# A change to a kernel

A Trainium2 kernel in Tile. Each change is traced through the code before it is run; then its result is given, and at the end why.

## The inputs

From the reference program:

~~~python
D_MODEL = 1024
BATCH = 1
SEQ = 256
DEPTH = 2
HEAD_DIM = 64
QBLK = 128
SPARSE_QCHUNK = 32
NEG_INF = -1e30
EPS = 1e-6
NSA_HEADS = 4
CMP_BLOCK = 32
CMP_STRIDE = 16
CMP_HIDDEN = 256
SEL_BLOCK = 64
SEL_TOPK = 8
NSA_WINDOW = 512
FORCE_BONUS = 1e4
SWA_HEADS = 4
SWA_KV_HEADS = 2
SWA_WINDOW = 128
MOBA_HEADS = 4
MOBA_BLOCK = 256
MOBA_TOPK = 3
MLA_HEADS = 4
MLA_Q_RANK = 384
MLA_KV_RANK = 128
MLA_NOPE = 64
MLA_ROPE = 32
MLA_V = 64
ROPE_THETA = 10000.0
N_BRANCH = 4
BRANCH_WIDTH = 256
N_GROUPS = 4
EXPERTS_PER_GROUP = 8
N_EXPERTS = N_GROUPS * EXPERTS_PER_GROUP
TOPK_IN_GROUP = 2
D_EXPERT = 256
MOE_BLOCK = 128
QK_NSA_Q = 0
QK_NSA_KC = 1
QK_NSA_KS = 2
QK_NSA_KW = 3
QK_SWA_Q = 4
QK_SWA_K = 5
QK_MOBA_Q = 6
QK_MOBA_K = 7
QK_MLA_Q = 8
QK_MLA_K = 9
N_QK = 10
D_IN = sum(IN_SIZES)
kernel_name = 'hybrid_nsa_swa_moba_mla_hmoe_trunk'
_drawn_inputs = setup_inputs
def setup_inputs(seed: int = 0) -> dict:
    key = jax.random.key(seed)
    ks = jax.random.split(key, 24)
    f32 = jnp.float32
    L = DEPTH
    D = D_MODEL
    def nrm(k, shape, fan_in, s=1.0):
        return (s * fan_in ** -0.5) * jax.random.normal(k, shape, f32)
    def gain(k, shape):
        return 1.0 + 0.05 * jax.random.normal(k, shape, f32)
    return {
        'x': jax.random.normal(ks[0], (BATCH, SEQ, D), f32),
        'c': jax.random.normal(ks[1], (BATCH, D), f32),
        'w_ada': nrm(ks[2], (L, D, 6 * D), D, 0.5),
        'b_ada': 0.02 * jax.random.normal(ks[3], (L, 6 * D), f32),
        'norm_gain': gain(ks[4], (L, 2, D)),
        'w_in': nrm(ks[5], (L, D, D_IN), D),
        'qk_gain': gain(ks[6], (L, N_QK, HEAD_DIM)),
        'cmp_pe': 0.02 * jax.random.normal(ks[7], (L, 2, CMP_BLOCK, HEAD_DIM), f32),
        'cmp_w1': nrm(ks[8], (L, 2, CMP_BLOCK * HEAD_DIM, CMP_HIDDEN), CMP_BLOCK * HEAD_DIM),
        'cmp_w2': nrm(ks[9], (L, 2, CMP_HIDDEN, HEAD_DIM), CMP_HIDDEN),
        'swa_sinks': jax.random.normal(ks[10], (L, SWA_HEADS), f32),
        'lat_gain_q': gain(ks[11], (L, MLA_Q_RANK)),
        'lat_gain_kv': gain(ks[12], (L, MLA_KV_RANK)),
        'rope_gain': gain(ks[13], (L, 2, MLA_ROPE)),
        'w_uq': nrm(ks[14], (L, MLA_Q_RANK, MLA_HEADS * (MLA_NOPE + MLA_ROPE)), MLA_Q_RANK),
        'w_ukv': nrm(ks[15], (L, MLA_KV_RANK, MLA_HEADS * (MLA_NOPE + MLA_V)), MLA_KV_RANK),
        'w_branch': nrm(ks[16], (L, N_BRANCH, BRANCH_WIDTH, D), BRANCH_WIDTH),
        'w_out': nrm(ks[17], (L, D, D), D),
        'w_coarse': nrm(ks[18], (L, D, N_GROUPS), D),
        'b_coarse': 0.01 * jax.random.normal(ks[19], (L, N_GROUPS), f32),
        'w_fine': nrm(ks[20], (L, D, N_EXPERTS), D),
        'b_fine': 0.01 * jax.random.normal(ks[21], (L, N_EXPERTS), f32),
        'w13': nrm(ks[22], (L, N_EXPERTS, D, 2 * D_EXPERT), D),
        'w2': nrm(ks[23], (L, N_EXPERTS, D_EXPERT, D), D_EXPERT),
    }
def setup_inputs(seed=0):
    import zlib
    import numpy as np
    out = dict(_drawn_inputs(seed))
    spreads = {}
    factors = {'qk_gain': 5.55,
     'cmp_pe': 8.0,
     'swa_sinks': 14.029,
     'lat_gain_q': 8.0,
     'lat_gain_kv': 6.852,
     'rope_gain': 7.624,
     'b_coarse': 7.047,
     'b_fine': 8.0}
    for name, (base, spread) in spreads.items():
        noise = np.random.default_rng([zlib.crc32(name.encode()), seed]).standard_normal(out[name].shape)
        drawn = base * np.exp(spread * noise) if base else spread * noise
        out[name] = jnp.asarray(drawn.astype(out[name].dtype))
    for name, factor in factors.items():
        out[name] = (out[name] * factor).astype(out[name].dtype)
    return out
~~~

## The kernel

This version passes the check below. Parts that the changes do not touch are left out, as marked.

~~~python
import math
from contextlib import ExitStack
import concourse.bass as bass
import concourse.tile as tile
from concourse import mybir
from concourse.bass import ds
from concourse._compat import with_exitstack
FT = mybir.dt.float32
FR = mybir.dt.float32r
I32 = mybir.dt.int32
U32 = mybir.dt.uint32
AF = mybir.ActivationFunctionType
OP = mybir.AluOpType
AX = mybir.AxisListType
S, D, DEPTH = 256, 1024, 2
KT = D // 128
EPS = 1e-6
NE, DE = 32, 256
CAP = 64
# ... lines 20 to 22 left out
CH = [(0, 512), (512, 396), (908, 512), (1420, 512), (1932, 384), (2316, 160)]
GATE0 = 2476
C_ID, C_DM, C_DW, C_MK, C_CM, C_VIS, C_COS, C_SIN, C_TRI, C_IOTA, C_EI, C_N = (
# ... lines 26 to 58 left out
def kernel_body(ctx, tc, x_in, c_in, w_ada, b_ada, norm_gain, w_in, qk_gain, cmp_pe, cmp_w1, cmp_w2,
# ... lines 60 to 62 left out
    V, A, G, T = nc.vector, nc.scalar, nc.gpsimd, nc.tensor
    SL = _slopes()
    cst = ctx.enter_context(tc.tile_pool(name="cst", bufs=1))
# ... lines 66 to 68 left out
    def dap(t, off, ap):
        return bass.AP(tensor=t.tensor, offset=t.offset + off, ap=ap)
    TAGS = {"q4": 8, "qk": 5, "VA": 1, "VB": 1, "VC": 1, "big8": 2, "o": 2, "oT": 2, "ws": 4, "hh": 1, "hl": 1,
            "gt": 4, "sm": 24, "smb": 6, "wr": 1, "cw2": 1, "G1": 1, "G2": 1}
    def T_(tag, shape, dt=FT):
        return sb.tile(shape, dt, name=tag, tag=tag, bufs=TAGS[tag])
    def at(shape, dt=FT):
        return ps.tile(shape, dt, name="at", tag="at", bufs=4)
    def mmb():
        return ps.tile([128, 512], FT, name="mm", tag="mm", bufs=4)
    plan, tiles, free = [], {}, {"ring": NRING, "q4": 0}
    nxt = [0]
    def unit(key, *dmas, tag="ring"):
        plan.append((key, dmas, tag))
    def advance():
        while nxt[0] < len(plan):
            key, dmas, tag = plan[nxt[0]]
# ... lines 86 to 88 left out
            if tag == "ring":
                t = sb.tile([128, 2048], FT, name="ring", tag="ring", bufs=NRING)
# ... lines 91 to 95 left out
            tiles[key] = t
            nxt[0] += 1
    def done(key):
        tiles.pop(key)
        free["q4" if key[0] == "w2" else "ring"] += 1
        advance()
    DIN = w_in.shape[2]
    def plan_key(key):
# ... lines 104 to 110 stand in the diff
            unit(key, (0, 4 * n, n, dap(w_in, (l * D + hf * 512) * DIN + c0,
                                        [[DIN, 128], [128 * DIN, 4], [1, n]])))
        elif kind == "cmp":
            _, _, i, hf = key
            unit(key, (0, 2048, 256, dap(cmp_w1, ((l * 2 + i) * 2048 + hf * 1024) * 256,
                                         [[256, 128], [128 * 256, 8], [1, 256]])))
        elif kind == "mla":
            unit(key, (0, 1152, 384, dap(w_uq, l * 384 * 384, [[384, 128], [128 * 384, 3], [1, 384]])),
                 (1152, 1664, None, dap(w_ukv, l * 128 * 512, [[512, 128], [1, 512]])))
        elif kind == "br":
            unit(key, (0, 2048, 1024, dap(w_branch, (l * 4 + key[2]) * 256 * D, [[D, 128], [128 * D, 2], [1, D]])))
        elif kind == "out":
            _, _, n, hf = key
            unit(key, (0, 2048, 512, dap(w_out, (l * D + hf * 512) * D + n * 512, [[D, 128], [128 * D, 4], [1, 512]])))
        elif kind == "w13":
            _, _, e, hf = key
            unit(key, (0, 2048, 512, dap(w13, ((l * NE + e) * D + hf * 512) * 512,
                                         [[512, 128], [128 * 512, 4], [1, 512]])))
        else:
            _, _, e, k = key
            unit(key, (0, 1024, None, dap(w2, ((l * NE + e) * DE + k * 128) * D, [[D, 128], [1, D]])), tag="q4")
    x = cst.tile([128, 2, D], FT, name="x")
    K = cst.tile([128, C_N], FT, name="K")
    crow = cst.tile([8, 128], FT, name="crow")
    A.dma_start(crow, dap(c_in, 0, [[128, 8], [1, 128]]))
    nc.sync.dma_start(K[:, :128], consts[:, :128])
    bada = cst.tile([12 * DEPTH, 512], FT, name="bada")
    A.dma_start(bada, dap(b_ada, 0, [[512, 12 * DEPTH], [1, 512]]))
    prow, wr, cw2 = {}, {}, {}
    def load_rows(l, eng):
        t = T_("smb", [R_N, 128])
        eng.dma_start(t[R_NORM:R_NORM + 16], dap(norm_gain, l * 2 * D, [[128, 16], [1, 128]]))
        eng.dma_start(t[R_QK:R_QK + 10].rearrange("p (a b) -> p a b", a=2),
                      dap(qk_gain, l * 640, [[64, 10], [0, 2], [1, 64]]))
        eng.dma_start(t[R_LQ:R_LQ + 3], dap(lat_gain_q, l * 384, [[128, 3], [1, 128]]))
        eng.dma_start(t[R_LKV:R_LKV + 1], dap(lat_gain_kv, l * 128, [[128, 1], [1, 128]]))
        eng.dma_start(t[R_PE:R_PE + 32], dap(cmp_pe, l * 4096, [[128, 32], [1, 128]]))
        prow[l] = t
    def load_weights(l):
        wr[l] = T_("wr", [128, KT, 40])
        G.memset(wr[l][:, :, 4:8], 0.0)
        G.dma_start(wr[l][:, :, 0:4], dap(w_coarse, l * D * 4, [[4, 128], [512, KT], [1, 4]]))
        G.dma_start(wr[l][:, :, 8:40], dap(w_fine, l * D * 32, [[32, 128], [4096, KT], [1, 32]]))
        cw2[l] = T_("cw2", [128, 2, 2, 64])
        G.dma_start(cw2[l], dap(cmp_w2, l * 2 * 256 * 64, [[64, 128], [16384, 2], [8192, 2], [1, 64]]))
    load_rows(0, A)
    rgain, sink, rb = [], [], []
    def load_rest():
        for l in range(DEPTH):
            t = cst.tile([128, 2, 32], FT, name=f"rgain{l}")
            G.dma_start(t, dap(rope_gain, l * 64, [[0, 128], [32, 2], [1, 32]]))
            rgain.append(t)
            t = cst.tile([128, 4], FT, name=f"sink{l}")
            G.dma_start(t, dap(swa_sinks, l * 4, [[0, 128], [1, 4]]))
            sink.append(t)
            t = cst.tile([128, 40], FT, name=f"rb{l}")
            G.memset(t[:, 4:8], -1e30)
            G.dma_start(t[:, 0:4], dap(b_coarse, l * 4, [[0, 128], [1, 4]]))
            G.dma_start(t[:, 8:40], dap(b_fine, l * 32, [[0, 128], [1, 32]]))
            rb.append(t)
        load_rows(1, G)
    ID = K[:, C_ID:C_ID + 128]
    one = cst.tile([128, 1], FT, name="one")
    V.memset(one, 1.0)
    ones = one.to_broadcast([128, 128])
    prm, prs, mlg, nsink = [], [], [], []
    def params(l):
        p = at([128, R_N])
        T.transpose(p, prow[l], ID[0:R_N, 0:R_N])
        t = cst.tile([128, R_N], FT, name=f"prm{l}")
        V.tensor_copy(t, p)
        prm.append(t)
        s = cst.tile([128, 10], FT, name=f"prs{l}")
        V.tensor_scalar(s, t[:, R_QK:R_QK + 10], 0.125, None, op0=OP.mult)
        prs.append(s)
        m = cst.tile([128, 2], FT, name=f"mlg{l}")
# ... lines 187 to 189 left out
        mlg.append(m)
    def sinks(l):
        n = cst.tile([128, 4], FT, name=f"nsink{l}")
        V.tensor_scalar(n, sink[l], -1.0, None, op0=OP.mult)
        nsink.append(n)
    def sm(n):
        return T_("sm", [128, n])
    def rsqrt(ss, n, inv, eng=None):
        v, y, t, u = sm(n), sm(n), sm(n), sm(n)
        E = eng or G
        E.tensor_scalar(v, ss, inv, EPS, op0=OP.mult, op1=OP.add)
        E.tensor_scalar(y.bitcast(I32), v.bitcast(I32), -0.5, float(0x5F3759DF), op0=OP.mult, op1=OP.add)
# ... lines 202 to 218 left out
    cs = cst.tile([128, KT], FT, name="cs")
    def silu_c():
        c = at([128, 8])
        T.transpose(c, crow, ID[0:8, 0:8])
        th, u = sm(8), sm(8)
        A.activation(th, c, AF.Tanh, scale=0.5)
# ... lines 225 to 243 stand in the diff
            A.activation(st["r"], st["p"], AF.Copy)
        def cols():
# ... lines 246 to 286 stand in the diff
        j = T_("gt", [128, 512])
        A.activation(j, eng_in, AF.Square, accum_out=ss[:, 2 * n + t:2 * n + t + 1])
    def rstd_of(ss):
        s2 = sm(2)
        V.tensor_tensor(s2, ss[:, 0:2], ss[:, 2:4], op=OP.add)
        return rsqrt(s2, 2, 1.0 / D, V)
    def transpose_bank(src, q):
        p = at([128, 2, 256])
        for i in range(2):
            for t in range(2):
                kt = 2 * q + i
                T.transpose(p[:, i, 128 * t:128 * t + 128], src[:, t, 128 * kt:128 * kt + 128], ID)
        return p
    def split(hi, lo, src):
        A.activation(hi, src, AF.Copy)
        V.tensor_tensor(lo, src, hi, op=OP.subtract)
    H = {}
    def gemm_units(l, c, n, fin):
        st = {}
        def spl(k):
            w = tiles[("in", l, c, k // 4)][:, (k % 4) * n:(k % 4) * n + n]
            st[k] = T_("ws", [128, 2, 512], FR)
            split(st[k][:, 0, :n], st[k][:, 1, :n], w)
            if k % 4 == 3:
                done(("in", l, c, k // 4))
        def mm(k):
            if k == 0:
                st["p"] = [mmb(), mmb()]
            w = st.pop(k)
            hh, hl = H["hh"], H["hl"]
            for i, (a, b) in enumerate(((hh, 0), (hl, 0), (hh, 1))):
                for t in range(2):
                    T.matmul(st["p"][t][:, :n], a[:, k, 128 * t:128 * t + 128], w[:, b, :n],
                             start=k == 0 and i == 0, stop=k == KT - 1 and i == 2)
            if k == KT - 1:
                fin(st["p"])
        return [(lambda k=k: spl(k), lambda k=k: mm(k), ("in", l, c, k // 4)) for k in range(KT)]
    R, VV, GL = {}, {}, {}
    def chunk_fin(c):
        def f(p):
            def cp(dst, src):
                A.activation(dst, src, AF.Copy)
            if c < 4:
                R[c] = T_("q4", [128, 2, 512])
            for t in range(2):
# ... lines 332 to 337 left out
                elif c == 1:
# ... lines 339 to 343 left out
                    A.activation(GL["t"][:, t], q[:, 128:140], AF.Tanh, scale=0.5)
                elif c == 2:
# ... lines 346 to 350 left out
                elif c == 3:
# ... lines 352 to 355 left out
                elif c == 4:
# ... lines 357 to 366 left out
    def gate_units(l, b, h):
        st = {}
        def fin(p):
            st["t"] = []
            for t in range(2):
                g = T_("gt", [128, 512])
                A.activation(g, p[t], AF.Tanh, scale=0.5)
                st["t"].append(g)
        def proj(t):
            w = tiles[("br", l, b)]
            p = mmb()
            for k in range(2):
                T.matmul(p, OT[b][:, k, 128 * t:128 * t + 128], w[:, k * D + 512 * h:k * D + 512 * h + 512],
                         start=k == 0, stop=k == 1)
            g = st["t"][t]
            dst = H["mixed"][:, t, 512 * h:512 * h + 512]
# ... lines 383 to 391 left out
    def out_units(l):
        st = {"w": {}}
        def mixed_t(f):
            a, b = T_("q4", [128, 4, 256], FR), T_("q4", [128, 4, 256], FR)
            for q in range(2):
                p = transpose_bank(H["mixed"], 2 * f + q)
                split(a[:, 2 * q:2 * q + 2], b[:, 2 * q:2 * q + 2], p)
# ... lines 399 to 404 stand in the diff
                done(("out", l, n, f))
        def mm(f, n, k):
            if f == 0 and k == 0:
                st["acc", n] = [mmb(), mmb()]
            w = st["w"].pop((f, n, k))
            hi, lo = st["m", f]
            for j, (a, b) in enumerate(((hi, 0), (lo, 0), (hi, 1))):
                for t in range(2):
# ... lines 413 to 422 stand in the diff
                u[f] += [(lambda f=f, n=n, k=k: spl(f, n, k), lambda f=f, n=n, k=k: mm(f, n, k), ("out", l, n, f))
                         for k in range(4)]
        m = [(None, lambda f=f: mixed_t(f), None) for f in range(2)]
        return m, u
    def prep(raw, n, groups):
# ... lines 428 to 432 left out
        ss = sm(2 * n)
        V.tensor_reduce(ss.rearrange("p (t h) -> p t h", t=2), sq.rearrange("p t (h d) -> p t h d", d=64),
                        axis=AX.X, op=OP.add)
# ... lines 436 to 438 left out
        for col, heads, copies, dst in groups:
            h0 = col // 64
            for t in range(2):
                o = xn[:, t, dst:dst + 64 * heads * copies].rearrange("p (h c d) -> p h c d", c=copies, d=64)
                i = r4[:, t, h0:h0 + heads, None, :].to_broadcast([128, heads, copies, 64])
                s = y[:, t, h0:h0 + heads, None, None].to_broadcast([128, heads, copies, 64])
# ... lines 445 to 447 left out
    def pairs(xn, col, n, dst, gain):
        p = at([128, 2, 256])
        for i in range(n):
            for t in range(2):
                T.transpose(p[:, i, 128 * t:128 * t + 128], xn[:, t, col + 128 * i:col + 128 * i + 128], ID)
        V.tensor_scalar(dst, p[:, 0:n], gain, None, op0=OP.mult)
    def scores(qf, kf, j):
        p0, p1 = at([128, 2, 128]), at([128, 2, 256])
# ... lines 456 to 460 left out
    def biased(p, j, slopes, table):
# ... lines 462 to 464 left out
        if slopes is None:
            mk = tab[:, None, 0:128].to_broadcast([128, 2, 128])
# ... lines 467 to 475 left out
        m = sm(4)
        m3 = m.rearrange("p (t i) -> p t i", t=2)
        V.tensor_reduce(m3[:, 0], s[:, :, 0:128], axis=AX.X, op=OP.max, negate=True)
        V.tensor_reduce(m3[:, 1], s[:, :, 128:384], axis=AX.X, op=OP.max, negate=True)
        return s, m3
    def exps(s, m3, j, sinks):
        su = sm(4)
        su3 = su.rearrange("p (t i) -> p t i", t=2)
        es = None
        if sinks is not None:
            V.tensor_tensor(m3, m3, sinks[1][:, None, j:4:2].to_broadcast([128, 2, 2]), op=OP.min)
            es = sm(4)
            G.tensor_tensor(es.rearrange("p (t i) -> p t i", t=2), m3,
                            sinks[0][:, None, j:4:2].to_broadcast([128, 2, 2]), op=OP.add)
        for i in range(2):
            A.activation(s[:, i, 0:128], s[:, i, 0:128], AF.Exp, bias=m3[:, 0, i:i + 1], accum_out=su3[:, 0, i:i + 1])
            A.activation(s[:, i, 128:384], s[:, i, 128:384], AF.Exp, bias=m3[:, 1, i:i + 1],
# ... lines 493 to 518 left out
    def attend(qf, kf, vf, slopes, table, oall, gate=None, sinks=None, add=False):
        st = [{}, {}]
# ... lines 521 to 574 left out
    def g_nsa(l):
# ... lines 576 to 603 left out
        X = T_("q4", [128, 2, 16, 32])
# ... lines 605 to 628 left out
        A.activation(th, hid, AF.Tanh, scale=0.5)
        yield
        V.scalar_tensor_tensor(th, th, 1.0, hid, op0=OP.add, op1=OP.mult)
# ... lines 632 to 678 left out
        cm = K[:, C_CM:C_CM + 64].rearrange("p (t n) -> p t n", t=2)
# ... lines 680 to 685 left out
        V.tensor_tensor(s, s, b32(m), op=OP.subtract)
# ... lines 687 to 709 left out
        V.tensor_tensor(tmp, o2, bc(rcc), op=OP.mult)
        G.tensor_tensor(oa, oa, tmp, op=OP.add)
# ... lines 712 to 743 left out
    def g_mla(l):
# ... lines 745 to 781 left out
        for t in range(2):
            p = at([128, 384])
            for k in range(3):
                T.matmul(p, cT[:, k, 128 * t:128 * t + 128], w[:, 384 * k:384 * k + 384], start=k == 0, stop=k == 2)
            p2 = at([128, 512])
            T.matmul(p2, cT[:, 3, 128 * t:128 * t + 128], w[:, 1152:1664], start=True, stop=True)
            A.activation(q[:, t], p, AF.Copy)
            A.activation(kv[:, t], p2, AF.Copy)
# ... lines 790 to 795 left out
        ss = sm(24)
# ... lines 797 to 800 left out
        V.tensor_reduce(s3[:, 0], sq4[:, :, :, 0:64], axis=AX.X, op=OP.add)
        V.tensor_reduce(s3[:, 1], sq4[:, :, :, 64:96], axis=AX.X, op=OP.add)
# ... lines 803 to 805 left out
        V.tensor_reduce(s3[:, 2], sk, axis=AX.X, op=OP.add)
# ... lines 807 to 811 left out
        V.tensor_tensor(rot[:, :, 0:4], q4[:, :, :, 64:96], y[:, 1, :, :, None].to_broadcast([128, 2, 4, 32]),
                        op=OP.mult)
        for t in range(2):
            G.tensor_tensor(rot[:, t, 0:4], rot[:, t, 0:4], rgain[l][:, 0, None, :].to_broadcast([128, 4, 32]),
                            op=OP.mult)
            G.tensor_tensor(rot[:, t, 4], rot[:, t, 4], rgain[l][:, 1], op=OP.mult)
        V.tensor_tensor(f[:, 0, :, :, 0:64], q4[:, :, :, 0:64], y[:, 0, :, :, None].to_broadcast([128, 2, 4, 64]),
                        op=OP.mult)
        V.tensor_tensor(f[:, 1, :, :, 0:64], kv4[:, :, :, 0:64], y[:, 2, :, :, None].to_broadcast([128, 2, 4, 64]),
                        op=OP.mult)
        yield
        for t in range(2):
            co = K[:, C_COS + 16 * t:C_COS + 16 * t + 16][:, None, :].to_broadcast([128, 5, 16])
            si = K[:, C_SIN + 16 * t:C_SIN + 16 * t + 16][:, None, :].to_broadcast([128, 5, 16])
# ... lines 826 to 832 left out
        V.tensor_tensor(ro[:, :, :, 0:16], ro[:, :, :, 0:16], tm[:, :, :, 0:16], op=OP.subtract)
        V.tensor_tensor(ro[:, :, :, 16:32], ro[:, :, :, 16:32], tm[:, :, :, 16:32], op=OP.add)
        V.tensor_copy(f[:, 0, :, :, 64:96], ro[:, :, 0:4])
        V.tensor_copy(f[:, 1, :, :, 64:96], ro[:, :, 4:5].to_broadcast([128, 2, 4, 32]))
        yield
        qk = []
        for i in range(2):
            for hp in range(2):
                p = at([96, 2, 256])
                for j in range(2):
                    for t in range(2):
                        T.transpose(p[:, j, 128 * t:128 * t + 128], f[:, i, t, 2 * hp + j], ID)
                d = T_("qk", [96, 2, 256])
                V.tensor_scalar(d, p, mlg[l][0:96, i:i + 1], None, op0=OP.mult)
                qk.append(d)
                yield
        od = T_("o", [128, 2, 4, 64])
        yield from attend(lambda h: qk[h // 2][:, h % 2], lambda h: qk[2 + h // 2][:, h % 2],
                          lambda h, k: kv4[:, k, h, 64:128], None, C_MK, od)
        yield from o_transposed(od, 3)
    AHEAD = 3
# ... lines 854 to 864 stand in the diff
                base += gemm_units(l, o[1], CH[o[1]][1], chunk_fin(o[1]))
            else:
                base += gate_units(l, o[1], o[2])
            if o == ("g", 3, 0):
                cut = len(base)
        every = len(base) / len(ada)
        fill, n = gemm_units(l, 0, CH[0][1], chunk_fin(0)), 0
        if l + 1 < DEPTH:
            base.insert(30, (None, lambda: params(l + 1), None))
        for i, b in enumerate(base):
            fill.append(b)
            if i == cut + 2:
                fill.append(m[0])
            while n < len(ada) and i + 1 >= (n + 1) * every * 0.97:
# ... lines 879 to 885 stand in the diff
        seen = set()
        def add(key):
            if key is not None and key not in seen:
                seen.add(key)
                plan_key(key)
# ... lines 891 to 896 stand in the diff
                    for j in range(2):
                        for k in range(2):
# ... lines 899 to 904 stand in the diff
                        add(("w13", l, 2 * p + e, hf))
                for k in range(2):
                    for e in range(2):
                        add(("w2", l, 2 * p + e, k))
    def mixers(l):
        fill = fills[l]
        pos = {"s": 0, "m": 0}
        def splits():
            while pos["s"] < len(fill) and pos["s"] < pos["m"] + AHEAD + 1:
                s = fill[pos["s"]]
# ... lines 915 to 919 left out
        def step():
            splits()
            m = fill[pos["m"]]
# ... lines 923 to 925 left out
            elif pos["s"] <= pos["m"] or (m[0] is None and m[2] is not None and m[2] not in tiles):
# ... lines 927 to 929 left out
            pos["m"] += 1
            pos["s"] = max(pos["s"], pos["m"])
            return True
        free["q4"] = 0
        rs = rstd_of(H["ss"])
# ... lines 935 to 940 stand in the diff
        A.activation(xn[:, 1], x[:, 1], AF.Copy, scale=rs[:, 1:2])
        H["hh"] = T_("hh", [128, KT, 256], FR)
        H["hl"] = T_("hl", [128, KT, 256], FR)
        a, b = MOD[l, "A1"], MOD[l, "sh1"]
        for q in range(4):
            p = transpose_bank(xn, q)
            h = T_("gt", [128, 2, 256])
            for i in range(2):
                kt = 2 * q + i
                V.tensor_scalar(h[:, i], p[:, i], a[:, kt:kt + 1], b[:, kt:kt + 1], op0=OP.mult, op1=OP.add)
            split(H["hh"][:, 2 * q:2 * q + 2], H["hl"][:, 2 * q:2 * q + 2], h)
        R.clear()
        OT.clear()
        H["mixed"] = T_("big8", [128, 2, D])
# ... lines 955 to 960 left out
        while pos["m"] < len(fill) or alive:
# ... lines 962 to 966 left out
                    advance()
            while pos["m"] < len(fill) and (credit >= 1 or not alive):
                if not step():
                    assert alive, fill[pos["m"]]
                    break
# ... lines 972 to 1009 stand in the diff
            for t in range(2):
                V.max(m[:, t], v[:, t])
            for t in range(2):
                V.max_index(i[:, t], m[:, t], v[:, t])
        mc, ic, gi = T_("sm", [128, 2, 8]), T_("sm", [128, 2, 8], U32), sm(2)
        top(L[:, :, 0:8], mc, ic)
        V.tensor_copy(gi, ic[:, :, 0])
        ng = T_("sm", [128, 2, 4])
        V.tensor_tensor(ng, ei[:, None, 0:4].to_broadcast([128, 2, 4]), gi[:, :, None].to_broadcast([128, 2, 4]),
# ... lines 1019 to 1021 left out
        V.scalar_tensor_tensor(lm4, ng[:, :, :, None].to_broadcast([128, 2, 4, 8]), -1e30, lf, op0=OP.mult, op1=OP.add)
        m2, i2, fi = T_("sm", [128, 2, 8]), T_("sm", [128, 2, 8], U32), sm(4)
        top(lm, m2, i2)
        fi3 = fi.rearrange("p (t i) -> p t i", t=2)
        V.tensor_copy(fi3, i2[:, :, 0:2])
        o12 = T_("smb", [128, 2, 2, 32])
        V.tensor_tensor(o12, ei[:, None, None, :].to_broadcast([128, 2, 2, 32]),
# ... lines 1029 to 1034 stand in the diff
        T.matmul(p[:, 1], ones, oh[:, 0], start=True, stop=False)
# ... lines 1036 to 1041 stand in the diff
        A.activation(ec, ec, AF.Exp)
        A.activation(e2, e2, AF.Exp)
        V.scalar_tensor_tensor(rk, p[:, 0:2], 1.0, oh, op0=OP.add, op1=OP.mult)
# ... lines 1045 to 1050 stand in the diff
            w3 = w1.rearrange("p (t i) -> p t i", t=2)
            V.reciprocal(w3[:, :, 0], den)
            V.tensor_scalar(w3[:, :, 0], w3[:, :, 0], 0.5, None, op0=OP.mult)
# ... lines 1054 to 1066 stand in the diff
        for t in range(2):
            V.tensor_tensor(sel[:, t], iota[:, None, :].to_broadcast([128, n, 64]),
                            rks[:, t, :, None].to_broadcast([128, n, 64]), op=OP.is_equal)
        return sel
    def selection_t(sel, n):
        p = at([128, n // 2, 256])
        for i in range(n // 2):
            for t in range(2):
                T.transpose(p[:, i, 128 * t:128 * t + 128],
                            sel[:, t, 2 * i:2 * i + 2].rearrange("p e s -> p (e s)").bitcast(FT), ID)
        st = T_("qk", [128, n // 2, 256], FR)
        A.activation(st, p, AF.Copy)
        return st
    def slot_weights(sel, ws, n):
        p = at([128, n // 2])
        for i in range(n):
            for t in range(2):
                T.matmul(p[64 * (i % 2):64 * (i % 2) + 64, i // 2:i // 2 + 1], sel[:, t, i].bitcast(FT),
                         ws[:, t, i:i + 1], start=t == 0, stop=t == 1)
        w = sm(n // 2)
        V.tensor_copy(w, p)
        return w
    def gather_bank(l, sel, n, q, xg, eng):
        m = 64 * n
        p = at([128, 2, m])
        for i in range(2):
            kt = 2 * q + i
            c = 0
            for t in range(2):
                for src in (H["hh"], H["hl"]):
                    T.matmul(p[:, i], src[:, t, 128 * kt:128 * kt + 128], sel[:, t].rearrange("p e s -> p (e s)"),
                             start=c == 0, stop=c == 3)
                    c += 1
        for i in range(2):
            kt = 2 * q + i
            a, b = MOD[l, "A2"][:, kt:kt + 1], MOD[l, "sh2"][:, kt:kt + 1]
            if eng is V:
                V.tensor_scalar(xg[:, kt], p[:, i], a, b, op0=OP.mult, op1=OP.add)
            else:
                A.activation(xg[:, kt], p[:, i], AF.Identity, bias=b, scale=a)
    def swiglu(p):
        th = T_("gt", [128, 256])
        A.activation(th, p[:, 0:256], AF.Tanh, scale=0.5)
        g = T_("gt", [128, 256])
        V.scalar_tensor_tensor(g, th, 1.0, p[:, 0:256], op0=OP.add, op1=OP.mult)
        V.tensor_tensor(g, g, p[:, 256:512], op=OP.mult)
        return g
    def hidden_t(g):
        p = at([128, 2, 128])
        for k in range(2):
            T.transpose(p[:, k], g[:, 128 * k:128 * k + 128], ID)
# ... lines 1118 to 1127 stand in the diff
            for t in range(2):
                for j in range(2):
                    T.matmul(acc[t][n], st[:, 128 * t:128 * t + 128], ys[n][:, j], start=first and j == 0,
                             stop=last and j == 1)
    def more_rounds(l):
        tot = nc.values_load(NRt[0:1, 16:17], min_val=0, max_val=3)
        with tc.If(tot > 0):
            with tc.For_i(0, NE // 2) as pi:
                rks = T_("sm", [128, 2, 2])
                V.tensor_copy(rks, rk[:, :, ds(2 * pi, 2)])
                wsl = T_("sm", [128, 2, 2])
                V.tensor_copy(wsl, W[:, :, ds(2 * pi, 2)])
                rounds = nc.values_load(NRt[0:1, ds(pi, 1)], min_val=0, max_val=3)
                with tc.For_i(0, rounds):
                    V.tensor_scalar(rks, rks, float(-CAP), None, op0=OP.add)
                    sel = selection(rks, 2)
                    st = selection_t(sel, 2)
                    w = slot_weights(sel, wsl, 2)
                    xg = T_("big8", [128, KT, 128])
                    for q in range(4):
                        gather_bank(l, sel, 2, q, xg, V)
                    p = at([128, 512])
                    for k in range(KT):
                        for e in range(2):
                            t = T_("gt", [128, 512])
                            nc.sync.dma_start(t, w13[l, ds(2 * pi + e, 1), 128 * k:128 * k + 128, :]
                                              .rearrange("a p n -> p (a n)"))
                            T.matmul(p[64 * e:64 * e + 64], xg[:, k, 64 * e:64 * e + 64], t, start=k == 0,
                                     stop=k == KT - 1)
                    gT = hidden_t(swiglu(p))
                    ys = []
                    for n in range(2):
                        p = at([128, 512])
                        for k in range(2):
                            for e in range(2):
                                t = T_("gt", [128, 512])
                                nc.sync.dma_start(t, w2[l, ds(2 * pi + e, 1), 128 * k:128 * k + 128,
# ... lines 1165 to 1184 stand in the diff
            SEL[q] = selection(rk[:, :, 4 * q:4 * q + 4], 4)
            XG[q] = T_("big8", [128, KT, 256])
        def prep_t(q):
            ST[q] = selection_t(SEL[q], 4)
            SW[q] = slot_weights(SEL[q], W[:, :, 4 * q:4 * q + 4], 4)
        def prep_g(q, b):
            gather_bank(l, SEL[q], 4, b, XG[q], V if b % 2 else A)
        def first(p):
            q, i = divmod(p, 2)
            h = at([128, 512])
            for k in range(KT):
                for e in range(2):
                    w = tiles[("w13", l, 2 * p + e, k // 4)]
                    c = 128 * i + 64 * e
                    T.matmul(h[64 * e:64 * e + 64], XG[q][:, k, c:c + 64], w[:, (k % 4) * 512:(k % 4) * 512 + 512],
                             start=k == 0, stop=k == KT - 1)
# ... lines 1201 to 1204 left out
        def second(p, gT):
            ys = []
            for n in range(2):
                y = at([128, 512])
                for k in range(2):
                    for e in range(2):
# ... lines 1211 to 1225 stand in the diff
        acc = [[mmb(), mmb()], [mmb(), mmb()]]
        prev = None
        for p in range(NP):
            q, i = divmod(p, 2)
            if p:
                g = first(p)
            nxt = q + 1 < NP // 2
            ys = None
            if prev is not None:
                ys = second(p - 1, prev)
# ... lines 1236 to 1242 left out
            if ys:
                pp = p - 1
                scatter(acc, ST[pp // 2][:, pp % 2], ys, pp == 0, False)
        p = NP - 1
        ys = second(p, prev)
        scatter(acc, ST[p // 2][:, p % 2], ys, False, True)
        last = l == DEPTH - 1
# ... lines 1250 to 1256 stand in the diff
                else:
                    square_sum(H["ss"], t, n, x[:, t, c:c + 512])
    plan_all()
    free["ring"] -= NRING - 2
    advance()
    nc.sync.dma_start(x, dap(x_in, 0, [[D, 128], [128 * D, 2], [1, D]]))
# ... lines 1263 to 1266 left out
    H["ss"] = sm(4)
    for n in range(2):
        for t in range(2):
            square_sum(H["ss"], t, n, x[:, t, 512 * n:512 * n + 512])
    params(0)
    for u in ada_units(0, 0):
# ... lines 1273 to 1276 left out
_INS = ['x', 'c', 'w_ada', 'b_ada', 'norm_gain', 'w_in', 'qk_gain', 'cmp_pe', 'cmp_w1', 'cmp_w2', 'swa_sinks',
        'lat_gain_q', 'lat_gain_kv', 'rope_gain', 'w_uq', 'w_ukv', 'w_branch', 'w_out', 'w_coarse', 'b_coarse',
        'w_fine', 'b_fine', 'w13', 'w2']
_OUT = ((1, S, D), 'float32')
def kernel(**inputs):
# ... lines 1282 to 1288 left out
    for name in _INS:
        a = _np.ascontiguousarray(inputs[name])
        arrays[f"in_{name}_dram"] = a
        args.append(nc.dram_tensor(f"in_{name}_dram", a.shape, _mybir.dt.from_np(a.dtype), kind="ExternalInput").ap())
    k = shape_constants()
    arrays["in_consts_dram"] = k
    args.append(nc.dram_tensor("in_consts_dram", k.shape, _mybir.dt.from_np(k.dtype), kind="ExternalInput").ap())
    args.append(nc.dram_tensor("out_0_dram", _OUT[0], _mybir.dt.from_np(_np.dtype(_OUT[1])),
# ... lines 1297 to 1301 left out
~~~

## The check

Each version is built for the chip and then run in the instruction-level simulator with its race detector on. The run must end, and the outputs must be finite and agree with the reference within bounds. A version can fail by a data race, a semaphore race, a deadlock, NaN or inf, wrong values, a read of memory that it has not written, or a refusal by the build. The simulator fills memory that was never written with NaN and refuses most reads of bytes that still belong to an earlier tile. Tile gives a tile its slot at its first write; tiles of one tag take their slots in the order in which the code first writes them, while other ready work may be reordered; a deadlock over slots is found when the kernel is built.

## Change 1, to the kernel above

~~~diff
--- before.py
+++ after.py
@@ -104,7 +104,11 @@
         kind, l = key[0], key[1]
         if kind == "ada":
             _, _, g, k = key
-            unit(key, (0, 2048, None, dap(w_ada, (l * D + k * 128) * 6 * D + g * 2048, [[6 * D, 128], [1, 2048]])))
+            if g < 2:
+                unit(key, (0, 2048, None, dap(w_ada, (l * D + k * 128) * 6 * D + g * 2048, [[6 * D, 128], [1, 2048]])))
+            else:
+                unit(key, (0, 2048, 1024, dap(w_ada, (l * D + k * 256) * 6 * D + (g + 2) * 1024,
+                                              [[6 * D, 128], [128 * 6 * D, 2], [1, 1024]])))
         elif kind == "in":
             _, _, c, hf = key
             c0, n = CH[c] if c < 6 else (GATE0 + (c - 6) * 512, 512)
@@ -225,19 +229,24 @@
         V.scalar_tensor_tensor(u, th, 1.0, c, op0=OP.add, op1=OP.mult)
         V.tensor_scalar(cs, u, 0.5, None, op0=OP.mult)
     MOD = {}
+    strips = cst.tile([128, 2], FT, name="strips")
+    V.tensor_tensor(strips, ID[:, 0:64:32], ID[:, 64:128:32], op=OP.add)
     def ada_units(l, g):
         st = {}
+        wide = g < 2
+        nk = KT if wide else KT // 2
         def mm(k):
             if k == 0:
                 st["p"] = mmb()
-                for j in range(4):
-                    i = l * 12 + g * 4 + j
+                for j in range(4 if wide else 2):
+                    i = l * 12 + (4 * g + j if wide else 2 * (g + 2) + j)
                     T.matmul(st["p"][32 * j:32 * j + 32], ID[0:12 * DEPTH, i:i + 1].to_broadcast([12 * DEPTH, 32]),
                              bada, start=True, stop=False)
             w = tiles[("ada", l, g, k)]
             for j in range(4):
-                T.matmul(st["p"][32 * j:32 * j + 32], cs[:, k:k + 1].to_broadcast([128, 32]), w[:, 512 * j:512 * j + 512],
-                         start=False, stop=k == KT - 1)
+                kt = k if wide else 2 * k + j // 2
+                T.matmul(st["p"][32 * j:32 * j + 32], cs[:, kt:kt + 1].to_broadcast([128, 32]),
+                         w[:, 512 * j:512 * j + 512], start=k == 0 and j >= 2 and not wide, stop=k == nk - 1)
             done(("ada", l, g, k))
         def evac():
             st["r"] = T_("gt", [128, 512])
@@ -246,41 +255,49 @@
             p = at([128, 4, 128])
             for b in range(4):
                 T.transpose(p[:, b], st["r"][:, 128 * b:128 * b + 128], ID)
-            m = cst.tile([128, 4, 4], FT, name=f"mod{l}{g}")
-            V.tensor_copy(m.rearrange("p j b -> p b j"), p[:, :, 0:128:32])
-            m = m.rearrange("p j b -> p (j b)")
-            if g == 0:
-                MOD[l, "sh1"], MOD[l, "sc1"] = m[:, 0:8], m[:, 8:16]
-            elif g == 1:
-                MOD[l, "sh2"] = m[:, 8:16]
+            if wide:
+                m = cst.tile([128, 4, 4], FT, name=f"mod{l}{g}")
+                V.tensor_copy(m.rearrange("p j b -> p b j"), p[:, :, 0:128:32])
+                m = m.rearrange("p j b -> p (j b)")
+                if g == 0:
+                    MOD[l, "sh1"], MOD[l, "sc1"] = m[:, 0:8], m[:, 8:16]
+                else:
+                    MOD[l, "sh2"] = m[:, 8:16]
             else:
-                MOD[l, "sc2"] = m[:, 0:8]
+                m = cst.tile([128, 2, 4], FT, name=f"mod{l}{g}")
+                V.tensor_copy(m.rearrange("p j b -> p b j"), p[:, :, 0:64:32])
+                V.tensor_tensor(m.rearrange("p j b -> p b j"), m.rearrange("p j b -> p b j"), p[:, :, 64:128:32],
+                                op=OP.add)
+                MOD[l, "sc2"] = m.rearrange("p j b -> p (j b)")
             if g != 1:
                 i = 0 if g == 0 else 1
                 a = cst.tile([128, 8], FT, name=f"A{i}{l}")
                 V.scalar_tensor_tensor(a, MOD[l, f"sc{i + 1}"], 1.0, prm[l][:, R_NORM + 8 * i:R_NORM + 8 * i + 8],
                                        op0=OP.add, op1=OP.mult)
                 MOD[l, f"A{i + 1}"] = a
+        def bias():
+            p = at([128, 40])
+            for k in range(KT):
+                T.matmul(p, MOD[l, "sh2"][:, k:k + 1].to_broadcast([128, 128]), wr[l][:, k], start=k == 0,
+                         stop=k == KT - 1)
+            MOD[l, "rb"] = cst.tile([128, 40], FT, name=f"rbias{l}")
+            V.tensor_tensor(MOD[l, "rb"], p, rb[l], op=OP.add)
         def rows():
-            if g == 2:
-                p = at([128, 40])
-                for k in range(KT):
-                    T.matmul(p, MOD[l, "sh2"][:, k:k + 1].to_broadcast([128, 128]), wr[l][:, k], start=k == 0,
-                             stop=k == KT - 1)
-                MOD[l, "rb"] = cst.tile([128, 40], FT, name=f"rbias{l}")
-                V.tensor_tensor(MOD[l, "rb"], p, rb[l], op=OP.add)
-            j0 = 0 if g == 1 else 2
-            t = T_(f"G{g}", [128, D])
+            i = 1 if g == 1 else 2
+            t = T_(f"G{i}", [128, D])
             for n in range(2):
-                j = j0 + n
                 p = at([128, 512])
-                T.matmul(p, one[32 * j:32 * j + 1].to_broadcast([1, 128]), st["r"][32 * j:32 * j + 1, :], start=True, stop=True)
+                c = ID[:, 32 * n:32 * n + 1] if wide else strips[:, n:n + 1]
+                T.matmul(p, c.to_broadcast([128, 128]), st["r"], start=True, stop=True)
                 A.activation(t[:, 512 * n:512 * n + 512], p, AF.Copy, scale=0.5 if g == 1 else 1.0)
-            MOD[l, f"g{g}"] = t
-        u = [(None, lambda k=k: mm(k), ("ada", l, g, k)) for k in range(KT)]
+            MOD[l, f"g{i}"] = t
+        u = [(None, lambda k=k: mm(k), ("ada", l, g, k)) for k in range(nk)]
         u.append((None, evac, None))
-        u.append((None, cols, None))
-        if g:
+        if g != 3:
+            u.append((None, cols, None))
+        if g == 1:
+            u.append((None, bias, None))
+        if g % 2:
             u.append((None, rows, None))
         return u
     def square_sum(ss, t, n, eng_in):
@@ -399,6 +416,7 @@
             st["m", f] = (a, b)
         def spl(f, n, k):
             w = tiles[("out", l, n, f)][:, 512 * k:512 * k + 512]
+            V.tensor_tensor(w, w, MOD[l, "g1"][:, 512 * n:512 * n + 512], op=OP.mult)
             st["w"][f, n, k] = T_("ws", [128, 2, 512], FR)
             split(st["w"][f, n, k][:, 0], st["w"][f, n, k][:, 1], w)
             if k == 3:
@@ -413,10 +431,7 @@
                     T.matmul(st["acc", n][t], a[:, k, 128 * t:128 * t + 128], w[:, b], start=f == 0 and k == 0 and j == 0,
                              stop=f == 1 and k == 3 and j == 2)
             if f == 1 and k == 3:
-                residual1(l, n, st["acc", n])
-                if n == 1:
-                    router_half(l, 0)
-                    router_half(l, 1)
+                residual1(n, st["acc", n])
         u = [[], []]
         for f in range(2):
             for n in range(2):
@@ -854,11 +869,16 @@
     RATE = 1.35
     ORDER = [("c", 1), ("c", 2), ("c", 3), ("g", 0, 0), ("g", 0, 1), ("c", 4), ("c", 5), ("g", 1, 0), ("g", 1, 1),
              ("g", 2, 0), ("g", 2, 1), ("g", 3, 0), ("g", 3, 1)]
+    PRE = {1: ada_units(1, 1)}
     def fill_list(l):
-        ada = ada_units(l, 1) + ada_units(l, 2)
+        ada = ada_units(l, 2) if l else ada_units(0, 1) + ada_units(0, 2)
+        if l:
+            ada = PRE[l][6:] + ada
         if l + 1 < DEPTH:
             ada += ada_units(l + 1, 0)
         m, u = out_units(l)
+        def rh():
+            H["rh"] = router_half(l, 0)
         base = []
         for o in ORDER:
             if o[0] == "c":
@@ -879,7 +899,7 @@
                 fill.append(ada[n])
                 n += 1
         fill += ada[n:]
-        fill += u[0][:4] + [m[1]] + u[0][4:] + u[1]
+        fill += u[0][:4] + [m[1]] + u[0][4:] + u[1][:6] + [(None, rh, None)] + u[1][6:]
         return fill
     fills = [fill_list(l) for l in range(DEPTH)]
     def plan_all():
@@ -891,6 +911,13 @@
         for k in range(KT):
             add(("ada", 0, 0, k))
         for l in range(DEPTH):
+            if l:
+                for k in range(4):
+                    add(("ada", l, 1, k))
+                for k in range(2):
+                    add(("in", l, 0, k))
+                for k in range(4, 6):
+                    add(("ada", l, 1, k))
             for i, u in enumerate(fills[l]):
                 add(u[2])
                 if i == CMP_AT:
@@ -899,6 +926,8 @@
                             add(("cmp", l, k, j))
                 if i == MLA_AT:
                     add(("mla", l))
+            for k in range(4):
+                add(("ada", l, 3, k))
             for p in range(NE // 2):
                 for hf in range(2):
                     for e in range(2):
@@ -935,6 +964,9 @@
         if l == 0:
             load_rest()
         load_weights(l)
+        if l:
+            for u in PRE[l][:6]:
+                u[1]()
         splits()
         xn = T_("big8", [128, 2, D])
         V.tensor_scalar(xn[:, 0], x[:, 0], rs[:, 0:1], None, op0=OP.mult)
@@ -972,38 +1004,41 @@
                 credit -= 1
         free["q4"] += 4
         advance()
-    def add_to_x(t, n, p, g, eng=None):
-        m = T_("gt", [128, 512])
+    def add_to_x(t, n, p):
         c = slice(512 * n, 512 * n + 512)
-        V.tensor_tensor(m, p, g[:, c], op=OP.mult)
-        (eng or V).tensor_tensor(x[:, t, c], x[:, t, c], m, op=OP.add)
-    def residual1(l, n, acc):
+        V.tensor_tensor(x[:, t, c], x[:, t, c], p, op=OP.add)
+    def residual1(n, acc):
         if n == 0:
             H["ss"] = sm(4)
         for t in range(2):
-            add_to_x(t, n, acc[t], MOD[l, "g1"], G if n == 0 or t == 1 else V)
+            add_to_x(t, n, acc[t])
         for t in range(2):
             square_sum(H["ss"], t, n, x[:, t, 512 * n:512 * n + 512])
     def router_half(l, n):
         if n == 0:
             H["h2"] = T_("big8", [128, KT, 256])
-        a = MOD[l, "A2"]
-        for q in (2 * n, 2 * n + 1):
-            p = transpose_bank(x, q)
+            H["lg"] = [at([128, 40]), at([128, 40])]
+        a, h2 = MOD[l, "A2"], H["h2"]
+        p = {q: transpose_bank(x, q) for q in (2 * n, 2 * n + 1)}
+        for q in p:
             for i in range(2):
                 kt = 2 * q + i
-                V.tensor_scalar(H["h2"][:, kt], p[:, i], a[:, kt:kt + 1], None, op0=OP.mult)
+                if q % 2:
+                    A.activation(h2[:, kt], p[q][:, i], AF.Copy, scale=a[:, kt:kt + 1])
+                else:
+                    V.tensor_scalar(h2[:, kt], p[q][:, i], a[:, kt:kt + 1], None, op0=OP.mult)
+        def mm():
+            for k in range(4 * n, 4 * n + 4):
+                for t in range(2):
+                    T.matmul(H["lg"][t], h2[:, k, 128 * t:128 * t + 128], wr[l][:, k], start=k == 0, stop=k == KT - 1)
+        return mm
     rk = cst.tile([128, 2, NE], FT, name="rk")
     W = cst.tile([128, 2, NE], FT, name="W")
     NRt = cst.tile([1, 17], I32, name="NRt")
-    def route(l, rs):
+    def route(l, rs, filler):
         L = T_("smb", [128, 2, 40])
-        h2 = H["h2"]
-        for t in range(2):
-            p = at([128, 40])
-            for k in range(KT):
-                T.matmul(p, h2[:, k, 128 * t:128 * t + 128], wr[l][:, k], start=k == 0, stop=k == KT - 1)
-            V.scalar_tensor_tensor(L[:, t], p, rs[:, t:t + 1], MOD[l, "rb"], op0=OP.mult, op1=OP.add)
+        for t in range(2):
+            V.scalar_tensor_tensor(L[:, t], H["lg"][t], rs[:, t:t + 1], MOD[l, "rb"], op0=OP.mult, op1=OP.add)
         ei = K[:, C_EI:C_EI + 32]
         lf = L[:, :, 8:40].rearrange("p t (g e) -> p t g e", g=4)
         def top(v, m, i):
@@ -1029,6 +1064,7 @@
                         fi3[:, :, :, None].to_broadcast([128, 2, 2, 32]), op=OP.is_equal)
         oh = T_("smb", [128, 2, 32])
         V.tensor_tensor(oh, o12[:, :, 0], o12[:, :, 1], op=OP.add)
+        filler(1)
         p = at([128, 3, 32])
         tri = K[:, C_TRI:C_TRI + 128]
         T.matmul(p[:, 0], tri, oh[:, 0], start=True, stop=True)
@@ -1036,6 +1072,7 @@
         T.matmul(p[:, 1], tri, oh[:, 1], start=False, stop=True)
         for t in range(2):
             T.matmul(p[:, 2], ones, oh[:, t], start=t == 0, stop=t == 1)
+        V.scalar_tensor_tensor(H["hl"][:, 1], x[:, 1], rs[:, 1:2], H["hh"][:, 1], op0=OP.mult, op1=OP.subtract)
         ec, e2, den, w1 = T_("sm", [128, 2, 4]), sm(2), sm(2), sm(4)
         G.tensor_tensor(ec, L[:, :, 0:4], mc[:, :, 0:1].to_broadcast([128, 2, 4]), op=OP.subtract)
         G.tensor_tensor(e2, m2[:, :, 1], m2[:, :, 0], op=OP.subtract)
@@ -1045,6 +1082,13 @@
         V.tensor_scalar(rk, rk, -1.0, None, op0=OP.add)
         cm = sm(16)
         V.tensor_reduce(cm[0:1], p[0:1, 2].rearrange("p (a b) -> p a b", b=2), axis=AX.X, op=OP.max)
+        def further():
+            nr = sm(17)
+            V.tensor_scalar(nr[0:1, 0:16], cm[0:1], float(CAP), None, op0=OP.is_gt)
+            for m in (2, 3):
+                V.scalar_tensor_tensor(nr[0:1, 0:16], cm[0:1], float(m * CAP), nr[0:1, 0:16], op0=OP.is_gt, op1=OP.add)
+            V.tensor_reduce(nr[0:1, 16:17], nr[0:1, 0:16], axis=AX.X, op=OP.max)
+            V.tensor_copy(NRt, nr[0:1])
         def weights():
             V.tensor_reduce(den, ec, axis=AX.X, op=OP.add)
             V.scalar_tensor_tensor(den, e2, 1.0, den, op0=OP.add, op1=OP.mult)
@@ -1054,13 +1098,7 @@
             V.tensor_tensor(w3[:, :, 1], w3[:, :, 0], e2, op=OP.mult)
             V.tensor_tensor(o12, o12, w3[:, :, :, None].to_broadcast([128, 2, 2, 32]), op=OP.mult)
             V.tensor_tensor(W, o12[:, :, 0], o12[:, :, 1], op=OP.add)
-            nr = sm(17)
-            V.tensor_scalar(nr[0:1, 0:16], cm[0:1], float(CAP), None, op0=OP.is_gt)
-            for m in (2, 3):
-                V.scalar_tensor_tensor(nr[0:1, 0:16], cm[0:1], float(m * CAP), nr[0:1, 0:16], op0=OP.is_gt, op1=OP.add)
-            V.tensor_reduce(nr[0:1, 16:17], nr[0:1, 0:16], axis=AX.X, op=OP.max)
-            V.tensor_copy(NRt, nr[0:1])
-        return weights
+        return further, weights
     iota = K[:, C_IOTA:C_IOTA + 64]
     def selection(rks, n):
         sel = T_("qk", [128, 2, n, 64], FR)
@@ -1118,10 +1156,11 @@
         t = T_("o", [128, 2, 128])
         A.activation(t, p, AF.Copy)
         return t
-    def weighted(p, w):
+    def weighted(p, w, gate):
+        g = T_("gt", [128, 512])
+        V.scalar_tensor_tensor(g, p, w, gate, op0=OP.mult, op1=OP.mult)
         y = T_("ws", [128, 2, 512], FR)
-        A.activation(y[:, 0], p, AF.Copy, scale=w)
-        V.scalar_tensor_tensor(y[:, 1], p, w, y[:, 0], op0=OP.mult, op1=OP.subtract)
+        split(y[:, 0], y[:, 1], g)
         return y
     def scatter(acc, st, ys, first, last):
         for n in range(2):
@@ -1165,20 +1204,31 @@
                                                         512 * n:512 * n + 512].rearrange("a p n -> p (a n)"))
                                 T.matmul(p[64 * e:64 * e + 64], gT[:, k, 64 * e:64 * e + 64], t, start=k == 0,
                                          stop=k == 1)
-                        ys.append(weighted(p, w))
+                        ys.append(weighted(p, w, MOD[l, "g2"][:, 512 * n:512 * n + 512]))
                     acc = [[mmb(), mmb()], [mmb(), mmb()]]
                     scatter(acc, st[:, 0], ys, True, True)
                     for t in range(2):
                         for n in range(2):
-                            add_to_x(t, n, acc[t][n], MOD[l, "g2"])
+                            add_to_x(t, n, acc[t][n])
     def experts(l):
+        units = ada_units(l, 3)
+        def filler(n):
+            for _ in range(n):
+                units.pop(0)[1]()
+        filler(2)
+        H["rh"]()
+        mm = router_half(l, 1)
         rs = rstd_of(H["ss"])
         H["hh"] = T_("hh", [128, 2, D], FR)
         H["hl"] = T_("hl", [128, 2, D], FR)
-        weights = route(l, rs)
         for t in range(2):
             A.activation(H["hh"][:, t], x[:, t], AF.Copy, scale=rs[:, t:t + 1])
-            V.scalar_tensor_tensor(H["hl"][:, t], x[:, t], rs[:, t:t + 1], H["hh"][:, t], op0=OP.mult, op1=OP.subtract)
+        xs = T_("ws", [128, 1024])
+        G.tensor_scalar(xs, x[:, 0], rs[:, 0:1], None, op0=OP.mult)
+        G.tensor_tensor(H["hl"][:, 0], xs, H["hh"][:, 0], op=OP.subtract)
+        mm()
+        filler(1)
+        further, weights = route(l, rs, filler)
         NP = NE // 2
         SEL, ST, SW, XG = {}, {}, {}, {}
         def prep_sel(q):
@@ -1211,15 +1261,17 @@
                         w = tiles[("w2", l, 2 * p + e, k)]
                         T.matmul(y[64 * e:64 * e + 64], gT[:, k, 64 * e:64 * e + 64], w[:, 512 * n:512 * n + 512],
                                  start=k == 0, stop=k == 1)
-                ys.append(weighted(y, SW[p // 2][:, p % 2:p % 2 + 1]))
+                ys.append(weighted(y, SW[p // 2][:, p % 2:p % 2 + 1], MOD[l, "g2"][:, 512 * n:512 * n + 512]))
             for k in range(2):
                 for e in range(2):
                     done(("w2", l, 2 * p + e, k))
             return ys
         prep_sel(0)
+        further()
         for b in range(4):
             prep_g(0, b)
         weights()
+        filler(2)
         more_rounds(l)
         g = first(0)
         prep_t(0)
@@ -1250,7 +1302,7 @@
         H["ss"] = sm(4)
         for n in range(2):
             for t in range(2):
-                add_to_x(t, n, acc[t][n], MOD[l, "g2"], G if t else V)
+                add_to_x(t, n, acc[t][n])
                 c = 512 * n
                 if last:
                     nc.sync.dma_start(dap(out, t * 128 * D + c, [[D, 128], [1, 512]]), x[:, t, c:c + 512])
~~~

### Trace

**Step 1. Hunks, in order.**
1. `plan_key`: for g ≥ 2 an ada unit is 256 rows by 1024 columns, from column `(g + 2) * 1024`.
2. `strips`, `ada_units.mm`: new [128,2] constant; `nk` = 4 when narrow; bank quadrants used differently.
3. `cols`, `bias`, `rows`: narrow sum of quadrants; router bias moves to g = 1; G2 comes from g = 3.
4. `spl`: multiplies the ring tile by `g1` in place. `mm`: residual without gate, no router call.
5. `PRE`, `fill_list`, `rh`: six units of layer 1 are pulled out; router half 0 enters the fill.
6. `plan_all`: new ring order. `mixers`: runs `PRE[l][:6]`.
7. `add_to_x`, `residual1`, `router_half`, `route`: `lg` in two `at` banks, `hl[:,1]` inside `route`, `further` split out.
8. `weighted`: gate folded in, one `gt` tile. `more_rounds`, `experts`: fillers, `xs` in tag `ws`, GpSimd writes `hl[:,0]`.

**Step 2. Do narrow weights and biases line up?** For g=2 the columns start at 4096, which is chunk 4 (sc2); g=3 starts at 5120 (g2). The tile is [2 row blocks][1024]. `w[:, 512 * j:...]` gives j=0,1 from row block 0 and j=2,3 from block 1, and `kt = 2 * k + j // 2` picks the same rows: k=0 uses cs 0 and 1, k=2 uses 4 and 5, k=3 uses 6 and 7. Bias row for l=1, g=3, j=1 is 12+10+1=23, the last of 24. The arithmetic agrees.

**Step 3. Is each quadrant opened once?** Narrow k=0: biases j=0,1 issue `start=True` on partitions 0–31 and 32–63. Their weight matmuls have `start=k == 0 and j >= 2 and not wide` false, so they add. j=2,3 have no bias and start on partitions 64–95 and 96–127. The Trainium skill's PSUM page says a starting matmul clears bits over the bank times only the quadrants it writes, so these do not clear 0–63. At k=1..3 all four accumulate. Wide stays: four biases, `start` false. All 128 rows are written before `evac`.

**Step 4. Are the halves summed properly?** `cols`, narrow: transposed columns 0 and 32 are copied to m, then 64 and 96 added; shapes are [128,4,2] on all three operands, with one PSUM input. `rows`, g=3: `strips[:, n]` is one at partitions 32n and 64+32n, so the matmul broadcasts r[32n]+r[64+32n]. For g=1 `ID[:, 32 * n]` picks rows 0 and 32, the first two 512 chunks from 2048, which is g1. `strips` reads K[:, :128], filled by the DMA above it if `C_ID` is 0; that constant is among the omitted lines, but that DMA was already issued early for the same ID.

**Step 5. Who writes each MOD name before its read?** `rb` needs sh2 (cols of g=1, one unit earlier), `wr[l]` (load_weights, before any of the fill) and `rb[l]` (load_rest at l=0). `A2` comes from g=2 cols, inside `ada`, and `fill += ada[n:]` precedes the out units. `g1` is now read in `spl`, which may run AHEAD = 3 units early. At l=0 its rows unit is number 12 of 28, with 16 ada units behind it; at l=1, PRE leaves mm6, mm7, evac, cols, bias, rows, so number 6 of 12, followed by six g=2 units. More than four units separate them from u[0]. `g2` is set by the sixth unit of g=3: 4 mm, evac, rows. Filler calls are 2, 1, 1 (in `route`), 2 = 6, and the last precedes `more_rounds` and `second`. No pop falls on an empty list.

**Step 6. Can a ring lookup miss?** Layer 1's plan is ada 0–3, in 0–1, ada 4–5. All w13 units are done by then, so the ring runs NRING ahead. Reading ada 4 needs plan index 6 after four releases: loaded 4+NRING, enough when NRING ≥ 3. NRING's value is left out; the initial `NRING - 2` does not settle it. After ada 5 the in tiles remain and the fill's first gemm takes them. In experts, ada(l,3,0..3) precede w13 and all out tiles are done. Each `done` advances. CMP_AT and MLA_AT, and the generators that wait for those units, are left out; fill indices shift by few places.

**Step 7. PSUM slots.** `mm` has four. PRE holds one while gemm 0 takes two: three. In experts the ada bank is one; `evac` reads it before `acc` takes four and before the If takes four. `at`: rh's two transposed banks are read by V and A. In experts `H["rh"]()` first writes `lg`, two banks; `router_half(l, 1)` takes two more: four. `mm()` waits only for their evacuations, which wait for nothing later. Then `lg` is read in `route` before its `p` is required. Matmul start at k=0 and stop at k=7 spans the two calls, in a bank each tile owns alone.

**Step 8. Is router half 0 early for x?** u[1] is n=0 k=0..3, then n=1. `residual1(0)` runs at its fourth unit; rh runs after the sixth. q=0,1 read columns 0–511, all updated by then. Half 1 runs in experts, after n=1. `h2` takes a big8 slot: xn and g_mla's `f` are finished, and mixed's last reads, in `mixed_t(1)`, come before rh in the fill, so two suffice.

**Step 9. hh, hl and GpSimd.** `hh` is written before `route`; `hl[:,1]` is written inside `route` and `hl[:,0]` before it, both ahead of `gather_bank`. GpSimd touches only SBUF: xs, x, rs, hh, hl. xs is [128,1024] fp32, 4096 bytes, equal to other `ws` tiles. Subtraction x·rs − hh matches the V form to rounding. The Trainium skill does not say whether a float32r output from GpSimd is refused; the output tile carries that dtype, as the V outputs do. This is the least certain legality point.

**Step 10. Gate folding.** Column scaling of w_out by g1 commutes with the row contraction, and G1 holds identical rows on all partitions. The in-place write to the ring tile precedes `split` and `done`. `weighted` computes p·w·gate: one PSUM tensor, SBUF scalar and tensor; hi plus lo reconstructs it. The scatter is linear, so plain `add_to_x` suffices, once in the loop and once at the end. No old gate call is left: all uses have three arguments.

**Step 11. Small tiles.** gt: `first(p)` keeps one g live, and weighted adds one per n; four slots rotate. `further` writes NRt before `more_rounds` loads it; cm stays live from `route`, and den and w1 are first written later in `weights`. SBUF: strips is one padded unit, mod2 tiles shrink; no real growth.

**Step 12. Weighing.** No printed line yields a certain fault. The riskiest new access is `lg`, held open across two calls with the `at` pool full; `route`'s read of `H["lg"][t]` before any further `at` write closes it. What remains is the GpSimd float32r write, and fill timing in omitted lines. The forecast is a pass.

Verdict before the run: it passes the check (chance of passing: 83 in 100).

### Result

The version passed the check.

## Why change 1 passed

A near version failed with a data race:

~~~text
PsumBankConflict: PSUM bank conflict (core 0): PE WRITE(at_3070) and the earlier PE WRITE(at_3070) both use PSUM bank 3, partitions 0-31, and nothing orders them: the earlier instruction is PE instruction #1399 and engine PE is only synchronized with PE instructions through #1390. PSUM collision: two Tensor Engine matmuls from different row tiles (stationary operands at SBUF partitions 0 and 64, tiling mode 32x128) write the same PSUM bank quadrant (partitions 0-127 and 0-127) without ordering. The PE array runs different row tiles of one tiling mode concurrently; on trn2 this is NRT error 1004 (PSUM_COLLISION) at 4 or more fp32 columns per matmul and silently wrong sums at 1-2 columns.
[cut]
~~~

From that version to this one:

~~~diff
--- before.py
+++ after.py
@@ -230,4 +230,6 @@
         V.tensor_scalar(cs, u, 0.5, None, op0=OP.mult)
     MOD = {}
+    strips = cst.tile([128, 2], FT, name="strips")
+    V.tensor_tensor(strips, ID[:, 0:64:32], ID[:, 64:128:32], op=OP.add)
     def ada_units(l, g):
         st = {}
@@ -286,8 +288,6 @@
             for n in range(2):
                 p = at([128, 512])
-                js = (n,) if wide else (n, n + 2)
-                for j in js:
-                    T.matmul(p, one[32 * j:32 * j + 1].to_broadcast([1, 128]), st["r"][32 * j:32 * j + 1, :],
-                             start=j == js[0], stop=j == js[-1])
+                c = ID[:, 32 * n:32 * n + 1] if wide else strips[:, n:n + 1]
+                T.matmul(p, c.to_broadcast([128, 128]), st["r"], start=True, stop=True)
                 A.activation(t[:, 512 * n:512 * n + 512], p, AF.Copy, scale=0.5 if g == 1 else 1.0)
             MOD[l, f"g{i}"] = t
~~~

The weakest place was the narrow `rows`, which must add rows 32n and 64+32n of `st["r"]` into one PSUM bank. The near version did it with two accumulating one-partition matmuls, `js = (n, n + 2)`, with operands at partitions 32n and 64+32n. These are different row tiles.

The message reports stationary operands at partitions 0 and 64, mode 32x128, both writing `at_3070` in bank 3. PE #1399 is the earlier write, and PE is synchronized only through #1390. That is likely j=0 and j=2 for n=0; the message names no source line.

The deciding rule is on the PSUM page and in the message: different row tiles of one tiling mode may not write one bank quadrant at the same time, and software must order them. TensorE queue order does not do so.

This version issues one matmul per bank: `T.matmul(p, c.to_broadcast([128, 128]), st["r"], start=True, stop=True)`. `strips[:, n:n + 1]` has ones at 32n and 64+32n, so a single 128-row contraction forms the sum. In the kernel before the change, the one-partition matmuls were safe because each had its own `at` bank with `start=True, stop=True`. The chip's behaviour is not run.

The trace in hindsight. The forecast was right. Step 4 is the deciding one: it showed that `strips` sums r[32n] and r[64+32n] and that a single matmul does it. It tested only the arithmetic, never which row tiles write the bank, and step 12 named `lg` as the riskiest access, so the real hazard stayed unasked. Step 6 left NRING, CMP_AT and MLA_AT open and step 4 left `C_ID` open, all on omitted lines. The pass settles for the checker that the ring lookups succeed and that the build accepts GpSimd's float32r output, step 9's doubt.

To carry over. When a change sums partition rows with short-contraction matmuls accumulating into one PSUM bank, check the operands' start partitions: different row tiles of one tiling mode on one bank quadrant need ordering, while one full-height matmul with a selector column avoids the pair.
